# A change to a kernel

A Trainium2 kernel in raw Bass. Each change is traced through the code before it is run; then its result is given, and at the end why.

## The inputs

From the reference program:

~~~python
D_MODEL = 1024
BATCH = 1
SEQ = 256
DEPTH = 2
GRID_W = 64
CTX_LEN = 256
EPS = 1e-6
ROPE_THETA = 10000.0
NEG = -1e30
HEAD_DIM = 64
BLOCK = 128
WINDOW = 128
FOURIER_DIM = D_MODEL // 2
FOURIER_GROUPS = 4
FOURIER_GROUP_DIM = FOURIER_DIM // FOURIER_GROUPS
WIN_HEADS = (D_MODEL // 2) // HEAD_DIM
WIN_KV_HEADS = WIN_HEADS // 4
MIX_IN_DIM = FOURIER_DIM + (WIN_HEADS + 2 * WIN_KV_HEADS) * HEAD_DIM
DIFF_HEADS = D_MODEL // (2 * HEAD_DIM)
FFN_DIM = 2816
N_EXPERTS = 8
TOP_K = 2
EXPERT_DIM = 7 * D_MODEL // 2
kernel_name = "hybrid_fourier_window_diffattn_moe_dit"
_drawn_inputs = setup_inputs
def setup_inputs(seed: int = 0) -> dict:
    key = jax.random.key(seed)
    ks = jax.random.split(key, 20)
    n_even = (DEPTH + 1) // 2
    n_odd = DEPTH // 2
    f32 = jnp.float32
    def w(k, shape, fan_in, gain=1.0):
        return jax.random.normal(k, shape, f32) * (gain * fan_in ** -0.5)
    return {
        "x": jax.random.normal(ks[0], (BATCH, SEQ, D_MODEL), f32),
        "c": jax.random.normal(ks[1], (BATCH, D_MODEL), f32),
        "ctx": jax.random.normal(ks[2], (BATCH, CTX_LEN, D_MODEL), f32),
        "c_ctx": jax.random.normal(ks[3], (D_MODEL,), f32),
        "ada_w": w(ks[4], (DEPTH, D_MODEL, 6 * D_MODEL), D_MODEL, 0.5),
        "ada_b": 0.01 * jax.random.normal(ks[5], (DEPTH, 6 * D_MODEL), f32),
        "norm_g": 1.0 + 0.01 * jax.random.normal(ks[6], (DEPTH, 4, D_MODEL), f32),
        "mix_in_w": w(ks[7], (n_even, D_MODEL, MIX_IN_DIM), D_MODEL),
        "mix_out_w": w(ks[8], (n_even, D_MODEL, D_MODEL), D_MODEL),
        "win_sink": 0.5 * jax.random.normal(ks[9], (n_even, WIN_HEADS), f32),
        "diff_qkv_w": w(ks[10], (n_odd, D_MODEL, 3 * D_MODEL), D_MODEL),
        "diff_out_w": w(ks[11], (n_odd, D_MODEL, D_MODEL), D_MODEL),
        "diff_lambda": 0.1 * jax.random.normal(ks[12], (n_odd, 4, HEAD_DIM), f32),
        "diff_subln_g": 1.0 + 0.01 * jax.random.normal(ks[13], (n_odd, 2 * HEAD_DIM), f32),
        "ffn_in_w": w(ks[14], (n_even, D_MODEL, 2 * FFN_DIM), D_MODEL),
        "ffn_out_w": w(ks[15], (n_even, FFN_DIM, D_MODEL), FFN_DIM),
        "router_w": w(ks[16], (n_odd, D_MODEL, N_EXPERTS), D_MODEL),
        "expert_in_w": w(ks[17], (n_odd, N_EXPERTS, D_MODEL, 2 * EXPERT_DIM), D_MODEL),
        "expert_out_w": w(ks[18], (n_odd, N_EXPERTS, EXPERT_DIM, D_MODEL), EXPERT_DIM),
    }
def setup_inputs(seed=0):
    import zlib
    import numpy as np
    out = dict(_drawn_inputs(seed))
    spreads = {}
    factors = {'norm_g': 3.357, 'win_sink': 64.0, 'diff_subln_g': 26.904}
    for name, (base, spread) in spreads.items():
        noise = np.random.default_rng([zlib.crc32(name.encode()), seed]).standard_normal(out[name].shape)
        drawn = base * np.exp(spread * noise) if base else spread * noise
        out[name] = __import__('jax').numpy.asarray(drawn.astype(out[name].dtype))
    for name, factor in factors.items():
        out[name] = (out[name] * factor).astype(out[name].dtype)
    return out
~~~

## The kernel

This version passes the check below. Parts that the changes do not touch are left out, as marked.

~~~python
from contextlib import ExitStack
import math
import numpy as np
import concourse.bass as bass
from concourse import mybir
F32 = mybir.dt.float32
F32R = mybir.dt.float32r
I32 = mybir.dt.int32
BF16 = mybir.dt.bfloat16
ACT = mybir.ActivationFunctionType
ALU = mybir.AluOpType
AX_X = mybir.AxisListType.X
P = 128
D = 1024
DK = D // P
SEQ = 256
TILES = 4
XT = 2
# ... lines 19 to 23 left out
NE = 8
ED = 3584
CAP = 96
GROUP = 32
# ... lines 28 to 31 left out
SCALE = HD ** -0.5
LAM_INIT = 0.8 - 0.6 * math.exp(-0.3)
RAW = 6
SPL = 3
BLK = 2048
# ... lines 37 to 47 left out
BANKS = {CAP: (512,) * 5 + (128,), SMALL: (512,) * 3 + (256,)}
def upto(cap, bank):
    return {CAP: (1, 2, 3, 4, 5, 6), SMALL: (1, 2, 3, 6, 6, 6)}[cap][bank]
def pass_upto(cap, bank):
    return {CAP: (1, 2, 3, 4, 5), SMALL: (1, 2, 5)}[cap][bank]
TURN_ORDER = {CAP: (4, 5, 0, 1, 2, 3), SMALL: (0, 1, 2, 3)}
def turned_upto(cap, bank):
    return {CAP: {4: 1, 0: 2, 1: 3, 2: 4, 3: 5}, SMALL: {0: 1, 1: 2, 2: 3, 3: 5}}[cap][bank]
def kept_upto(cap, bank):
# ... lines 57 to 72 stand in the diff
def first_fetches():
    place = {b: s for s, b in enumerate([b for b in USES if b[0] != "O"][:IN_SLOTS] +
                                        [b for b in USES if b[0] == "O"][:OUT_SLOTS])}
    free = {s: USE_AT[b] for b, s in place.items()}
    fills, count, fetches = {b: 1 for b in place}, [1] * (IN_SLOTS + OUT_SLOTS), []
    for b in USES:
        if b in place:
            continue
        fits = [s for s in free if s < IN_SLOTS or b[0] == "O"]
# ... lines 82 to 90 left out
def capacity(rnd, e):
    return SMALL if rnd == 0 and e in SMALL_PLACES else CAP
# ... lines 93 to 100 left out
def sums_at(i, place):
# ... lines 102 to 105 left out
    at = 2 * (i - 6) + place - 1
# ... lines 107 to 112 left out
T_ID, T_TRI, T_ROPE, T_DFT = 0, 128, 384, 576
T_MOE = T_DFT + 1280
T_ALL = T_MOE + 128 * 3 + 16
def constant_tables():
# ... lines 117 to 122 left out
    for tile in range(XT):
        tok = tile * P + r
        for axis, pos in enumerate((tok // 64, tok % 64)):
            ang = (pos[:, None].astype(np.float32) * inv[None, :]).astype(np.float64)
            at = T_ROPE + tile * 32 + axis * 16
# ... lines 128 to 144 left out
def backbone(nc, x, c, ctx_in, c_ctx, ada_w, ada_b, norm_g, mix_in_w, mix_out_w, win_sink, diff_qkv_w,
# ... lines 146 to 150 left out
    RES = sb("residual", [P, TILES, D])
    ID = sb("ident", [P, P])
    CST = sb("cond_stationary", [P, DK, 32])
# ... lines 154 to 162 left out
    RSTD = sb("rstd", [P, 16])
# ... lines 164 to 168 left out
    SUMS = sb("row_sums", [P, 4])
# ... lines 170 to 172 left out
    GSUB = sb("subln_col", [P, 2])
# ... lines 174 to 176 left out
    ORD = sb("order", [1, NE], I32)
# ... lines 178 to 188 left out
    PA = sb("pos_assign", [P, NE + 1, 2, XT])
    CUR = sb("cur_pa", [P, 2, XT])
    def area(*specs):
        with ExitStack() as s:
            return [s.enter_context(nc.sbuf_tensor(n, sh, dt)) for n, sh, dt in specs]
    R0 = RAW * BLK
    W0 = 2 * SPL * BLK + 8192
    WRAW, WHI, WLO, HT, WORK, MODB, T2 = area(
        ("w_raw", [P, RAW, BLK], F32), ("w_hi", [P, SPL, BLK], F32R), ("w_lo", [P, SPL, BLK], F32R),
        ("h_t", [P, 2, DK, 512], F32R), ("work", [P, 12288], F32), ("mod_buf", [P, 1536], F32), ("tables", [P, 512], F32))
    _, ASP = area(("pad_a", [P, R0 + W0 + 12288], F32), ("act_split", [P, 2, 2, 512], F32R))
# ... lines 200 to 217 stand in the diff
        n = int(np.prod(dims))
        v = WORK[:, off:off + n]
        if len(dims) == 1:
            return v
        names = "abcd"[:len(dims)]
        return v.rearrange(f"p ({' '.join(names)}) -> p {' '.join(names)}",
                           **{k: d for k, d in zip(names[1:], dims[1:])})
    F_N = work(0, TILES, 512)
    V0 = work(2048, TILES, P)
# ... lines 227 to 243 left out
    OA = work(10240, XT, D)
    ROT1 = MODB[:, 0:512]
    XN = {0: work(5120, TILES, D), 1: work(0, TILES, D), 2: work(4096, TILES, D)}
    TF = {0: work(0, 2, 512), 1: work(4096, 2, 512), 2: work(8192, 2, 512)}
    JUNK0 = work(1024, D)
    POST = {0: (work(5120, 2, D), work(7168, D), (work(8192, D), work(10240, D)), work(9216, D)),
            1: (work(0, 2, D), work(2048, D), (work(11264, D), work(10240, D)), work(3072, D)),
            2: (POST2[:, 0:1, :], POST2[:, 1, :], POST2[:, 2, :], POST2[:, 3, :]),
# ... lines 252 to 258 stand in the diff
    SINKU = SINK.rearrange("p (k j) -> p j k", k=2)
    TRI, ROPE = T2[:, 0:256], T2[:, 256:448]
    UPPER, ONES, IOTA, IOTA8 = TM[:, 0:P], TM[:, P:2 * P], TM[:, 2 * P:3 * P], TM[:, 3 * P:3 * P + 16]
    mod = nc.dram_tensor("mod_scratch", [2, 2, 6 * D], F32, kind="Internal").ap()
    ps = stack.enter_context(nc.psum_tensor("ps", [P, 8, 512], F32))
    PSF = ps.rearrange("p b n -> p (b n)")
    def sem(name):
        return stack.enter_context(nc.semaphore(name))
# ... lines 267 to 270 left out
    w_landed = [sem(f"w_landed{i}") for i in range(IN_SLOTS + OUT_SLOTS)]
# ... lines 272 to 347 left out
    v_even = sem("v_even")
    v_odd = sem("v_odd")
    lam_dve = sem("lam_dve")
    lam_exp = sem("lam_exp")
# ... lines 352 to 358 stand in the diff
    router_cols = sem("router_cols")
    bias_rdy = sem("bias_rdy")
    parts_rdy = sem("parts_rdy")
    parts_evac = sem("parts_evac")
    x_scaled = sem("x_scaled")
    counts_rdy = sem("counts_rdy")
    logits_rdy = sem("logits_rdy")
# ... lines 366 to 379 left out
    tr_bank = sem("tr_bank")
    actt_bank = sem("actt_bank")
    ptt_ready = sem("ptt_ready")
    pt_done = sem("pt_done")
    gate_done = sem("gate_done")
    y_hi = sem("y_hi")
    y_lo = sem("y_lo")
    comb_rdy = sem("comb_rdy")
    acc_done = sem("acc_done")
# ... lines 389 to 427 left out
    for n, (kind, i) in enumerate(raw_order):
        s = n % RAW
        total[s] += 16 * (len(blocks[i]) if kind == "w" else 1)
        if kind == "w":
            slot_w[i], land_w[i] = s, total[s]
        else:
            slot_a[i], land_a[i] = s, total[s]
# ... lines 435 to 440 stand in the diff
                return work(4096, ED)
            return work(0, ED) if s == KEEP else WMOE[:, at:at + ED]
        return (work(7680, BLK), WMOE[:, 22528:24576], XW[:])[s - IN_SLOTS]
    LATER_SLOTS = (0, 1, 2, 3)
    def nth(kind, i):
        return i + {"G": 0, "U": DK, "O": 2 * DK}[kind]
# ... lines 447 to 470 left out
    UNIT_BANK = {0: ((0, 1, 2, 3), (4, 5, 6, 7)), 1: ((0, 1, 2, 3), (4, 5, 6, 7)), 2: ((0, 1, 2, 3), (2, 3, 6, 7))}
    block = stack.enter_context(nc.Block())
    @block.sync
    def _(sp):
        sp.dma_start(MROW[0:8, 0, :], c[0].rearrange("(k p) -> k p", p=P)).then_inc(crow_in, 16)
        sp.dma_start(MROW[8:16, 0, :], c_ctx.rearrange("(k p) -> k p", p=P)).then_inc(crow_in, 16)
        sp.dma_start(ID[:], tables[:, T_ID:T_ID + P]).then_inc(crow_in, 16)
        for t in range(XT):
            sp.dma_start(RES[:, t, :], x[0, t * P:(t + 1) * P, :]).then_inc(x_in, 16)
        for n, (kind, i) in enumerate(raw_order):
            if n >= RAW:
                was, j = raw_order[n - RAW]
                if was == "w":
                    sp.wait_ge(lo_done, j + 1)
                elif j < PE_ADA:
                    sp.wait_ge(ada_used, j + 1)
                else:
                    sp.wait_ge(ada_added, j - PE_ADA + 1)
            slot = n % RAW
            if kind == "ada":
                sp.dma_start(WRAW[:, slot, :], ada_block(i)).then_inc(landed[slot], 16)
                continue
            for src, dims, p0, pn in blocks[i]:
                sp.dma_start(slot_view(slot, dims, p0, pn), src).then_inc(landed[slot], 16)
            if i == 0:
                for t in range(XT):
                    sp.dma_start(RES[:, XT + t, :], ctx_in[0, t * P:(t + 1) * P, :]).then_inc(ctx_in_sem, 16)
            if i == 2:
                sp.dma_start(T2[:, 0:448], tables[:, T_TRI:T_TRI + 448]).then_inc(tab_in, 16)
                sp.dma_start(DFT, tables[:, T_DFT:T_DFT + 1280]).then_inc(tab_in, 16)
                sp.dma_start(SINK[:], win_sink.broadcast_to([P, 8])).then_inc(tab_in, 16)
                sp.dma_start(GSUB[:, 0:1], diff_subln_g.rearrange("a p -> p a")).then_inc(small_in, 16)
                sp.dma_start(RW[:], router_w[0].rearrange("(k p) e -> p k e", p=P)).then_inc(small_in, 16)
        def fetch(rnd, kind, e, i, order=None):
            done = w_landed[moe_slot(rnd, kind, e, i)]
            w = moe_view(rnd, kind, e, i)
            place = order[e] if order else e
            if kind == "O":
                rows = expert_out_w[0, place, 256 * i:256 * i + 256, :]
                sp.dma_start(w, rows.rearrange("(p j) n -> p j n", j=2)).then_inc(done, 16)
            else:
                c0 = 0 if kind == "G" else ED
                sp.dma_start(w, expert_in_w[0, place, i * P:(i + 1) * P, c0:c0 + ED]).then_inc(done, 16)
        def experts(rnd):
            if rnd == 0:
                sp.wait_ge(lo_done, B_MOE - 4)
                fetch(0, "G", 0, 0)
                sp.wait_ge(lo_done, B_MOE - 2)
                fetch(0, "G", 0, 1)
                sp.wait_ge(scores, U0 + U1)
                fetch(0, "G", 0, 2)
                fetch(0, "O", 0, 0)
                sp.wait_ge(pv_done, U0 + U1)
                fetch(0, "G", 0, 4)
                sp.wait_ge(lo_done, B_MOE)
                fetch(0, "G", 0, 3)
                sp.wait_ge(used, B_MOE)
# ... lines 528 to 535 stand in the diff
                        sp.wait_ge(order_rdy, 1)
                        order += [sp.value_load(ORD[0:1, j:j + 1], min_val=0, max_val=NE - 1) for j in RANK_AT[1:]]
                    sp.wait_ge(used, B_MOE + after)
                    fetch(0, kind, e, i, order)
                return
            sp.wait_ge(used, moe_base(rnd))
            with sp.Fori(0, NE) as e:
                for kind in ("G", "U"):
                    for i in range(DK):
                        n = nth(kind, i)
                        sp.wait_ge(used, moe_base(rnd) + e * EB +
                                   (n - LATER_IN + 1 if n >= LATER_IN else 2 * DK - LATER_IN + n + 1 - EB))
                        fetch(rnd, kind, e, i)
                for i in range(ED // 256):
                    n = nth("O", i)
                    sp.wait_ge(used, moe_base(rnd) + e * EB +
# ... lines 552 to 554 left out
        sp.wait_ge(flag_rdy, 1)
        more = sp.value_load(CNT[0:1, 0:1], min_val=0, max_val=1)
        with sp.If(more > 0):
            for rnd in range(1, ROUNDS):
                experts(rnd)
            sp.wait_ge(over_rdy, XT)
        sp.end_ifs()
        for t in range(XT):
            sp.wait_ge(fin_rdy, t + 1)
            sp.dma_start(out[0, t * P:(t + 1) * P, :], POST[3][2][t]).then_inc(out_done, 16)
        sp.wait_ge(out_done, 16 * XT)
    @block.gpsimd
    def _(pool):
        def bias(g):
            for c_ in range(4):
                at = 2048 * (g % 3) + 512 * c_
                src = ada_b[g // 3:g // 3 + 1, at:at + 512].broadcast_to([2, 512])
                pool.dma_start(MT[32 * c_:32 * c_ + 2, g % 2, :], src).then_inc(bias_in[g % 2], 16)
        def store(g):
            pool.wait_ge(ada_out, g + 1)
            for c_ in range(4):
                at = 2048 * (g % 3) + 512 * c_
                pool.dma_start(mod[g // 3, :, at:at + 512],
                               MT[32 * c_:32 * c_ + 2, g % 2, :]).then_inc(mod_stored[g], 16)
# ... lines 579 to 589 left out
        def gate_rows(p):
            layer, piece, gi = [(0, 2, 1), (0, 5, 3), (1, 2, 1)][p]
            gb, ngb = POST[p][0], POST[p][1]
            for st in range(gb.shape[1]):
                src = mod[layer, st:st + 1, piece * D:(piece + 1) * D]
                pool.dma_start(gb[:, st, :], src.broadcast_to([P, D])).then_inc(gate_in, 16)
            pool.dma_start(ngb, norm_g[layer, gi:gi + 1, :].broadcast_to([P, D])).then_inc(gate_in, 16)
# ... lines 597 to 620 left out
        pool.dma_start(T2[:, 0:256], lam_row.broadcast_to([P, 256])).then_inc(lam_in, 16)
# ... lines 622 to 629 left out
    def _(act):
        at = [0]
        def hi_upto(n):
            for b in range(at[0], min(n, B_MOE)):
# ... lines 634 to 636 left out
                act.activation(WHI[:, b % SPL, :], WRAW[:, slot_w[b], :], ACT.Copy).then_inc(hi_done, 1)
            at[0] = max(at[0], n)
        squared = [0]
        def sqrt(c0, n, count=D, of=None):
            act.wait_ge(*(of or (sq_done, squared[0])))
            act.activation(STD[:, c0:c0 + n], SS[:, c0:c0 + n], ACT.Sqrt, bias=EPSC[:],
                           scale=1.0 / count).then_inc(std_ready, 1)
# ... lines 644 to 648 left out
        def norm_hi(s, st, ahead=None):
            for u in range(4):
# ... lines 651 to 654 left out
                act.activation(HT[:, 0, 2 * u:2 * u + 2, 256 * st:256 * st + 256],
                               TF[s][:, n % 2, :].rearrange("p (k t) -> p k t", k=2), ACT.Copy).then_inc(ht_hi, 1)
# ... lines 657 to 661 left out
        def xn(s, event_n, tiles):
            act.wait_ge(rstd_ready, event_n)
            for t in tiles:
                act.activation(XN[s][:, t, :], RES[:, t, :], ACT.Copy, scale=RSTD[:, 4 + t:5 + t]).then_inc(xn_ready, 1)
# ... lines 666 to 689 left out
        def act_hi_part(k):
# ... lines 691 to 695 left out
            act.activation(act_split(0, k), ACTF[:, k, :], ACT.Copy).then_inc(hidden_hi, 1)
# ... lines 697 to 700 left out
        act.activation(CST[:, :, 0:2], ps[:, 7, 0:16].rearrange("p (s k) -> p k s", s=2),
                       ACT.Copy).then_inc(cond_rdy, 1)
# ... lines 703 to 708 left out
        for h in range(2):
            act.activation(WHI[:, 0, 1024 * h:1024 * h + 1024], WRAW[:, slot_w[0], 1024 * h:1024 * h + 1024],
                           ACT.Copy).then_inc(hi_half if h == 0 else hi_done, 1)
        at[0] = 1
# ... lines 713 to 727 left out
        act.activation(F_N, ps[:, 0:4, :], ACT.Copy).then_inc(f_copied, 1)
# ... lines 729 to 737 left out
        act.activation(V0[:, 2:4, :], ps[:, 2:4, P:2 * P], ACT.Copy).then_inc(kv_ctx, 1)
        for n in range(9):
            if n < 8:
# ... lines 741 to 743 left out
                act.activation(AT0[:, n % 2, :], ps[:, 4 + n % 2, :], ACT.Copy).then_inc(at_ready, 1)
            if n >= 1:
                u = n - 1
                act.wait_ge(dft2, u + 1)
                act.activation(HT[:, 0, u % 4, 256 * (u // 4):256 * (u // 4) + 256], ps[:, Z_BANK[u % 2], 0:256],
                               ACT.Copy).then_inc(z_hi, 1)
        act.wait_ge(qk_tr, 1)
        act.activation(KT0, ps[:, 0, :], ACT.Copy).then_inc(qk_evac, 1)
        for j in range(4):
            act.wait_ge(qk_tr, j + 2)
            act.activation(QT0[:, j, :], ps[:, (j + 1) % 4, :], ACT.Copy).then_inc(qk_evac, 1)
        def exps0(u):
# ... lines 756 to 759 left out
            for kv in range(2):
                act.activation(PR0[:, p + kv, 0:nk], ps[:, p + kv, 0:nk], ACT.Exp, bias=NEGM[:, p + kv:p + kv + 1],
                               scale=SCALE, accum_out=SUMS[:, p + kv:p + kv + 1])
            act.activation(ES[:, p:p + 2], TS[:, p:p + 2], ACT.Exp).then_inc(exps, 1)
        def output0(u):
            t, j = u // 4, u % 4
            act.wait_ge(pv_done, u + 1)
            act.activation(HT[:, 0, 4 + j, t * P:t * P + P], ps[:, 6, 0:P], ACT.Copy).then_inc(z_hi, 1)
        exps0(0)
        exps0(1)
        for u in range(U0):
            nc_ = 4 if u < 8 else 2
            for kv in range(2):
# ... lines 773 to 775 left out
                act.activation(PTU[:, u % 2, kv, 0:nc_, :],
                               ps[:, 4 + kv, 0:nc_ * P].rearrange("p (c q) -> p c q", c=nc_),
                               ACT.Copy).then_inc(pt_even if kv == 0 else pt_odd, 1)
# ... lines 779 to 805 left out
        def nat_evac_q(n):
            act.wait_ge(nat_tr, n + 1)
            if n < 2:
                act.activation(QT1[:, 4 * n:4 * n + 4, :],
                               ps[:, 4 * n:4 * n + 2, :].rearrange("p b (j t) -> p (b j) t", j=2),
                               ACT.Copy).then_inc(nat_evac, 1)
            else:
                k0, b0, b2 = 4 * (n - 2), QKV_BANK[n][0], QKV_BANK[n][2]
                act.activation(KT1[:, k0:k0 + 2, :], ps[:, b0:b0 + 2, :], ACT.Copy)
                act.activation(KT1[:, k0 + 2:k0 + 4, :], ps[:, b2:b2 + 2, :], ACT.Copy).then_inc(nat_evac, 1)
        for n in range(6):
# ... lines 817 to 826 left out
            if n in (2, 3):
                act.wait_ge(nat_tr, n)
                b2 = QKV_BANK[n][2]
                act.activation(NAT[:, 2:4, :], ps[:, b2:b2 + 2, :], ACT.Copy).then_inc(nat_ctx, 1)
            if n >= 4:
                b0 = QKV_BANK[n][0]
                act.activation(V1[:, 0:2, 512 * (n - 4):512 * (n - 4) + 512], ps[:, b0:b0 + 2, :],
                               ACT.Copy).then_inc(v_even, 1)
# ... lines 835 to 851 left out
        def heads_hi(t):
            for b in range(2):
                act.wait_ge(o_tr, 2 * t + b + 1)
                act.activation(ZT[:, 0, 4 * b:4 * b + 4, P * t:P * t + P],
                               ps[:, HEAD_BANK[t] + b, :].rearrange("p (h q) -> p h q", h=4), ACT.Copy,
                               scale=GSUB[:, 1:2]).then_inc(z_hi, 1)
        exps1(0)
        exps1(1)
        for u in range(U1):
# ... lines 861 to 864 left out
            act.activation(PT2[:, p, :, :], ps[:, 4 + p, :].rearrange("p (c q) -> p c q", c=4),
                           ACT.Copy).then_inc(pt_even if p == 0 else pt_odd, 1)
# ... lines 867 to 881 left out
        def logit_parts(t):
            act.wait_ge(parts_rdy, t + 1)
            act.activation(PART[:, t, :], ps[:, 6, P * t:P * t + P], ACT.Copy).then_inc(parts_evac, 1)
# ... lines 885 to 888 left out
        for b in range(2):
            act.wait_ge(h_tr, b + 1)
            act.activation(HTF[:, 4 * b:4 * b + 4, 0:P], ps[:, 4 + b, :].rearrange("p (k t) -> p k t", k=4),
                           ACT.Copy).then_inc(h_evac, 1)
        logit_parts(0)
        for t in range(XT):
            act.wait_ge(post_done, 9 + t)
            square(RES[:, t, :], POST[2][3], 4 + t)
        sqrt(4, 2)
# ... lines 898 to 906 stand in the diff
            def hte(e, cap):
                g = NE * rnd + e
                for k in range(DK):
                    if k % 4 == 0:
                        act.wait_ge(gather_rdy, 2 * g + k // 4 + 1)
                    bank, at = gather_at(k)
                    act.activation(HTE[:, k, 0:cap], ps[:, bank, at * cap:(at + 1) * cap], ACT.Identity,
                                   bias=COL[:, k:k + 1], scale=ACOL[:, 0, k:k + 1]).then_inc(hte_ready, 1)
            def silu(e):
                g, cap = NE * rnd + e, capacity(rnd, e)
                for b, n in enumerate(BANKS[cap]):
                    if b + 1 < len(BANKS[cap]):
                        act.wait_ge(in_done, 10 * g + pass_upto(cap, b))
                    else:
# ... lines 921 to 940 stand in the diff
                    for p0, np_, bank, c0, nc_, q0, d0 in half:
                        ins = act.activation(YS[q0:q0 + np_, 0, d0:d0 + nc_], ps[p0:p0 + np_, bank, c0:c0 + nc_],
                                             ACT.Copy)
                    ins.then_inc(y_hi, 1)
            if rnd:
                with act.Fori(0, NE) as e:
                    hte(e, CAP)
                    silu(e)
                    transposed(e)
                    yhi(e)
                return
# ... lines 952 to 976 stand in the diff
                act.wait_ge(acc_done, 4 * NE * rounds - 1 + 2 * t)
                if t:
                    act.wait_ge(sq, 1)
                act.activation(POST[3][3], YACC[:, t, :], ACT.Square, accum_out=SS[:, 4 + t:5 + t]).then_inc(sq, 1)
            act.wait_ge(sq, XT)
            act.activation(STD[:, 4:4 + XT], SS[:, 4:4 + XT], ACT.Sqrt, bias=EPSC[:], scale=1.0 / D).then_inc(std, 1)
# ... lines 983 to 990 left out
    def _(pe):
        def mm(out_, l, r, first, last):
            return pe.matmul(out_, l, r, start=first, stop=last, skip_group_check=True)
# ... lines 994 to 1009 left out
        def norm_tr_stage(s, st):
# ... lines 1011 to 1016 left out
            for u in range(4):
                if st == 0 and u == 3 and s:
                    pe.wait_ge(cols_read, s + 1)
                bank = UNIT_BANK[s][st][u]
# ... lines 1021 to 1025 left out
        def linear(b, src, streams, banks, before=None, done=None, between=None):
# ... lines 1027 to 1080 left out
        for n in range(9):
# ... lines 1082 to 1090 left out
            if n >= 1:
# ... lines 1092 to 1099 left out
                mm(z, DFT[:, 1152:1280], AT0[:, u % 2, 256:512], False, True).then_inc(dft2, 1)
# ... lines 1101 to 1329 left out
        mm(ps[:, 7, 96:96 + NE], ONES, RBIAS[:, 0, :], True, True).then_inc(bias_rdy, 1)
# ... lines 1331 to 1335 left out
        fold(1).then_inc(logits_rdy, 1)
        pe.wait_ge(assign_rdy, 1)
        before, every = COUNT[:, 0, :], COUNT[:, 1, :]
        mm(ps[:, 5, 0:8], before, ASB[:, 0, :], True, True)
        mm(ps[:, 5, 8:16], before, ASB[:, 1, :], True, False)
# ... lines 1341 to 1347 stand in the diff
        def in_block(cap, k, w, hold, ended):
            first, last = k == 0, k == DK - 1
            for b, n in enumerate(BANKS[cap]):
                if first:
                    hold(b)
                for q in range(4):
                    if cap == SMALL:
                        tg, cols = q % 2, w[:, ED // 2 * (q // 2) + 512 * b:ED // 2 * (q // 2) + 512 * b + n]
                    elif b == 5:
                        tg, cols = 2, w[:, 3072 + 256 * (q // 2):3328 + 256 * (q // 2)].rearrange(
                            "p (d j) -> p j d", j=2)[:, q % 2, :]
                    elif q < 3:
                        tg, cols = q, w[:, 512 * b:512 * b + 512]
                    else:
                        tg, cols = b % 3, w[:, 2560 + 512 * (b // 3):3072 + 512 * (b // 3)]
                    ins = mm(ps[group(q), b, 0:n], HTE[:, k, group(tg)], cols, first, last)
# ... lines 1364 to 1366 left out
        def hidden(m, j, tg):
            c_, half = m // 2, m % 2
            if c_ < 5:
                tile, q = 4 * c_ + 2 * half + j, tg
# ... lines 1371 to 1382 stand in the diff
                last = m == 13 and j == 1
                for tg in range(3):
                    mm(ps[group(tg), 6, :], hidden(m, j, tg), w[:, j, 0:512], first, last)
                mm(ps[group(3), 6, :], hidden(m, j, 0), w[:, j, 512:1024], first, last)
                for n, (tg, c_) in enumerate(QUARTERS):
                    ins = mm(ps[group(n), 7, 0:256], hidden(m, j, tg),
                             w[:, j, 512 + 256 * c_:768 + 256 * c_], first, last)
            return ins
        def small_out_block(m, w):
            for j in range(2):
                first = m == 0 and j == 0
                last = m == 13 and j == 1
                for n in range(4):
                    c_, tg = n // 2, n % 2
# ... lines 1397 to 1399 left out
        def experts(rnd):
            def gather(e):
                g, cap = NE * rnd + e, capacity(rnd, e)
                pe.wait_ge(onehot_rdy, g + 1)
                if not isinstance(g, int) or g:
                    before = capacity(rnd, e - 1) if rnd == 0 else CAP
                    pe.wait_ge(pt_done, g)
                    pe.wait_ge(actt_bank, 6 * (g - 1) + (2 if before == CAP else 0))
# ... lines 1408 to 1421 stand in the diff
                g, cap = NE * rnd + e, capacity(rnd, e)
                def turn():
                    if not isinstance(g, int) or g:
                        pe.wait_ge(pt_done, g)
                    for t in range(XT):
                        ins = pe.transpose(ps[0:cap, 5, P * (t + 1):P * (t + 2)], ONEHOT[:, 0 if rnd else e % 2, t, 0:cap], ID[:])
                    ins.then_inc(ptt_ready, 1)
                banks = [b for b in TURN_ORDER[cap] if b < 5]
                for b in TURN_ORDER[cap]:
# ... lines 1431 to 1435 left out
                    if b < 5:
                        ins.then_inc(tr_bank, step(turned_upto, cap, banks, banks.index(b)))
# ... lines 1438 to 1442 left out
            def product(kind, e, i):
                g, cap = NE * rnd + e, capacity(rnd, e)
                if kind == "O":
                    if i == 0:
                        pe.wait_ge(actt_bank, 6 * g + 6)
                    return (out_block if cap == CAP else small_out_block)(i, weights(kind, e, i)).then_inc(used, 1)
                def hold(b):
                    if kind == "U":
                        pe.wait_ge(silu_bank, 6 * g + upto(cap, b))
                    elif b >= 4:
                        pe.wait_ge(hte_ready, DK * g + 4 * (b - 3))
                    elif not isinstance(g, int) or g:
                        pe.wait_ge(actt_bank, 6 * (g - 1) + kept_upto(capacity(rnd, e - 1) if rnd == 0 else CAP, b))
                def ended(b, ins):
                    ins.then_inc(in_done, pass_upto(cap, b) - (pass_upto(cap, b - 1) if b else 0))
                if kind == "G":
                    pe.wait_ge(hte_ready, DK * g + i + 1)
                in_block(cap, i, weights(kind, e, i), hold, ended).then_inc(used, 1)
            if rnd:
                with pe.Fori(0, NE) as e:
                    g = NE * rnd + e
                    pe.wait_ge(y_lo, 2 * g)
                    pe.wait_ge(acc_done, 4 * g + 1)
# ... lines 1466 to 1472 left out
                    pe.wait_ge(y_lo, 2 * g + 2)
                    pe.wait_ge(pt_done, g + 1)
                    for i in range(4):
                        combine(e, i, i)
                return
            gather(0)
            for kind in ("G", "U"):
                for k in range(DK):
                    product(kind, 0, k)
# ... lines 1482 to 1513 stand in the diff
                    for k in range(DK):
                        ins = mm(ps[:, 4 + k // 4, P * (k % 4):P * (k % 4) + P], ID[0:DK, k:k + 1].broadcast_to([DK, P]),
                                 MROW[0:DK, 0, :], True, True)
                    ins.then_inc(gate_spread, 1)
            pe.wait_ge(acc_done, 4 * NE - 3)
            for i in range(4):
                pe.wait_ge(y_lo, 2 * e + 1 + i % 2)
                combine(e, i, i)
# ... lines 1522 to 1529 left out
    def _(dve):
        at = [0]
        links = [0]
        def link(ins):
            links[0] += 1
            ins.then_inc(dve_chain, 1)
            dve.wait_ge(dve_chain, links[0])
# ... lines 1537 to 1614 left out
        def gated(p, t):
            gb, _, tmp, _ = POST[p]
            return dve.tensor_tensor(tmp[t % 2].rearrange("p (a b) -> p a b", a=2), ps[:, 2 * t:2 * t + 2, :],
                                     gb[:, t // 2, :].rearrange("p (a b) -> p a b", a=2), ALU.mult)
        def gated_product(t):
            gb, _, tmp, _ = POST[2]
# ... lines 1621 to 1695 left out
        def ctx_norm(u):
            if u == 3:
# ... lines 1698 to 1700 left out
                dve.tensor_scalar(XN[0][:, 3, :], RES[:, 3, :], RSTD[:, 7:8], None, ALU.mult).then_inc(xn_ready, 1)
# ... lines 1702 to 1758 left out
        def add_block(a):
# ... lines 1760 to 1762 left out
            for st, total_ in enumerate(ADA_SUM[g]):
                c_ = CST[:, k, st:st + 1]
# ... lines 1765 to 1877 left out
        link(dve.scalar_tensor_tensor(out=ACOL[:, 0, :], in0=COL[:, DK:2 * DK], scalar=1.0, in1=COL[:, 32:40],
                                      op0=ALU.add, op1=ALU.mult))
# ... lines 1880 to 1902 left out
        dve.sem_inc(x_scaled, 1)
# ... lines 1904 to 1909 left out
        dve.wait_ge(logits_rdy, 1)
# ... lines 1911 to 1913 left out
        def first_max(lg, m, i_, oh):
# ... lines 1915 to 1918 left out
            link(dve.tensor_tensor(oh, io8, i_.broadcast_to(wide), ALU.is_equal))
        first_max(L, M1, I1, O1)
        link(dve.scalar_tensor_tensor(out=L2, in0=O1, scalar=NEG, in1=L, op0=ALU.mult, op1=ALU.add))
        first_max(L2, M2, I2, O2)
        link(dve.tensor_tensor(ASB[:], O1, O2, ALU.add))
        dve.sem_inc(assign_rdy, 1)
# ... lines 1925 to 1930 stand in the diff
            dve.wait_ge(e_ready, 1)
            link(dve.tensor_scalar(GT, EX, 1.0, None, ALU.add))
            link(dve.reciprocal(GA, GT))
            link(dve.tensor_tensor(GB, GA, EX, ALU.mult))
            link(dve.tensor_tensor(EQ, O1, GA.broadcast_to(wide), ALU.mult))
            link(dve.tensor_tensor(CD, O2, GB.broadcast_to(wide), ALU.mult))
# ... lines 1937 to 1959 left out
        def experts(rnd):
            def onehot(src, e):
                g, cap, at = NE * rnd + e, capacity(rnd, e), 0 if rnd else e % 2
                if rnd or e >= 2:
                    dve.wait_ge(ptt_ready, g if rnd else g - 1)
                dve.tensor_copy(CUR[:], src).then_inc(cur_done, 1)
                dve.wait_ge(cur_done, g + rnd + 1)
                for t in range(XT):
# ... lines 1968 to 1973 stand in the diff
                    for p0, np_, bank, c0, nc_, q0, d0 in half:
                        ins = dve.tensor_tensor(YS[q0:q0 + np_, 1, d0:d0 + nc_], ps[p0:p0 + np_, bank, c0:c0 + nc_],
                                                YS[q0:q0 + np_, 0, d0:d0 + nc_].bitcast(F32), ALU.subtract)
                    ins.then_inc(y_lo, 1)
            def gate(e, place):
                dve.wait_ge(acc_done, 4 * (NE * rnd + e) + 1)
                dve.tensor_copy(GCUR[:], G9[:, :, bass.ds(place + 1, 1)]).then_inc(gate_done, 1)
                dve.wait_ge(gate_done, NE * rnd + e + 1)
            def accumulate(e, i, bank):
                g, (t, h) = NE * rnd + e, (i // 2, i % 2)
                dve.wait_ge(comb_rdy, 4 * g + i + 1)
                dve.wait_ge(acc_done, 4 * g + 1)
                o = YACC[:, t, 512 * h:512 * h + 512]
                dve.scalar_tensor_tensor(out=o, in0=ps[:, bank, :], scalar=GCUR[:, t, :], in1=o,
                                         op0=ALU.mult, op1=ALU.add).then_inc(acc_done, 1)
            def product(e):
                g, cap = NE * rnd + e, capacity(rnd, e)
                for b, n in enumerate(BANKS[cap]):
                    dve.wait_ge(silu_bank, 6 * g + upto(cap, b))
                    if b + 1 < len(BANKS[cap]):
                        dve.wait_ge(in_done, 10 * g + 5 + pass_upto(cap, b))
                    else:
                        dve.wait_ge(used, used_at(rnd, "U", e, DK - 1))
                    dve.tensor_tensor(sil(b, n), sil(b, n), ps[:, b, 0:n], ALU.mult).then_inc(
                        prod_bank, upto(cap, b) - (upto(cap, b - 1) if b else 0))
            def place_of(e):
                return PA[:, bass.ds(e, 1), :, :].rearrange("p o a t -> p (o a) t")
            if rnd:
                dve.wait_ge(gather_rdy, NE * rnd * 2)
                if rnd == 1:
                    less = RANK[:, 2, :].unsqueeze(2).broadcast_to([P, NE, XT])
                    dve.tensor_tensor(PA[:, 0:NE, 0, :], PA[:, 0:NE, 0, :], less, ALU.subtract).then_inc(caps_taken, 1)
                    dve.wait_ge(caps_taken, 1)
                dve.tensor_scalar(PA[:, :, 0, :], PA[:, :, 0, :], -float(CAP), None, ALU.add).then_inc(cur_done, 1)
                dve.wait_ge(cur_done, 9 * rnd)
# ... lines 2009 to 2014 stand in the diff
                        accumulate(e, i, i)
                dve.wait_ge(acc_done, 4 * NE * (rnd + 1) + 1)
                return
            onehot(PA[:, 0, :, :], 0)
            dve.wait_ge(counts_rdy, 1)
            expert_order()
            overflow_flag()
            expert_gates()
            dve.memset(YACC[:], 0.0).then_inc(acc_done, 1)
# ... lines 2024 to 2048 stand in the diff
        def finish(lk, sq, std, rdy):
            gb, _, tmp, _ = POST[3]
            dve.wait_ge(gate_kept, 2)
            for t in range(XT):
                lk(dve.tensor_tensor(tmp[t], YACC[:, t, :], gb[:, 0, :], ALU.mult))
            dve.wait_ge(sq, XT)
            rstd(4, 2, D, lk, (std, 1))
# ... lines 2056 to 2093 left out
~~~

## The check

Each version is built for the chip and then run in the instruction-level simulator with its race detector on. The run must end, and the outputs must be finite and agree with the reference within bounds. A version can fail by a data race, a semaphore race, a deadlock, NaN or inf, wrong values, a read of memory that it has not written, or a refusal by the build. The simulator fills memory that was never written with NaN and refuses most reads of bytes that still belong to an earlier tile.

## Change 1, to the kernel above

~~~diff
--- before.py
+++ after.py
@@ -57,16 +57,14 @@
     return {CAP: {4: 1, 5: 2, 0: 3, 1: 4, 2: 5, 3: 6}, SMALL: {0: 1, 1: 2, 2: 3, 3: 6}}[cap][bank]
 def step(count, cap, banks, i):
     return count(cap, banks[i]) - (count(cap, banks[i - 1]) if i else 0)
-LATE = 3
 def first_round():
     order = [("G", 0, k) for k in range(DK)] + [("U", 0, k) for k in range(DK)]
     for e in range(NE - 1):
-        ins = [("G", e + 1, k) for k in range(DK)] + [("U", e + 1, k) for k in range(DK)]
-        for i, b in enumerate(ins):
-            order += [b] + ([("O", e, i - LATE)] if i >= LATE else [])
-        order += [("O", e, m) for m in range(2 * DK - LATE, ED // 256)]
+        for k in range(DK - 1):
+            order += [("G", e + 1, k), ("O", e, 2 * k), ("O", e, 2 * k + 1)]
+        order += [("G", e + 1, DK - 1)] + [("U", e + 1, k) for k in range(DK)]
     return order + [("O", NE - 1, m) for m in range(ED // 256)]
-IN_SLOTS, OUT_SLOTS = 8, 3
+IN_SLOTS, OUT_SLOTS = 9, 3
 KEEP = 4
 USES = first_round()
 USE_AT = {b: n for n, b in enumerate(USES)}
@@ -200,18 +198,18 @@
     _, ZT, P1, PT1 = area(("pad_z", [P, R0 + W0 - 8192], F32), ("z_t1", [P, 2, DK, 256], F32R), ("p1", [P, 4, 512], F32),
                           ("pt1", [P, 4, 256], F32))
     _, POST2 = area(("pad_p", [P, R0 + W0 - 4096], F32), ("post2", [P, 4, D], F32))
-    (WMOE, HTE, YS, PTR, YACC, ONEHOT, ACT20, SIL5) = area(
+    (WMOE, HTE, YS, PTR, YACC, ONEHOT, SIL5) = area(
         ("w_moe", [P, R0 + 2 * SPL * BLK], F32), ("h_te", [P, DK, CAP], F32), ("y_split", [P, 2, D], F32R),
-        ("onehot_t", [P, 2, 2 * P], F32R), ("y_acc", [P, XT, D], F32), ("onehot", [P, 2, XT, CAP], F32),
-        ("act_t_end", [P, P], F32), ("silu_end", [P, P], F32))
+        ("onehot_t", [P, 2 * P], F32R), ("y_acc", [P, XT, D], F32), ("onehot", [P, 2, XT, CAP], F32),
+        ("silu_end", [P, P], F32))
     _, XW = area(("pad_x", [P, R0 + W0 - BLK], F32), ("w_extra", [P, BLK], F32))
-    _, HN = area(("pad_b", [P, R0 + W0 + 12288], F32), ("h_nat", [P, XT, D], F32))
+    _, WLATE, SIL34 = area(("pad_b", [P, R0 + W0 + 9728], F32), ("w_late", [P, ED], F32), ("silu_more", [P, 2, 512], F32))
     TM = RES[:, 2, 0:400]
     SIL = RES[:, 2:4, :].rearrange("p a b -> p (a b)")[:, 512:2048]
     def sil(bank, n=512):
         if bank < 3:
             return SIL[:, 512 * bank:512 * bank + n]
-        return SIL5[:] if bank == 5 else WMOE[:, (3584, 7680)[bank - 3]:(3584, 7680)[bank - 3] + n]
+        return SIL5[:] if bank == 5 else SIL34[:, bank - 3, 0:n]
     def act_split(part, k):
         return ASP[:, part, k, :] if k < 2 else HT[:, part, (k - 2) % 8, :]
     def work(off, *dims):
@@ -252,7 +250,6 @@
             3: (work(3072, 1, D), None, (work(0, D), work(1024, D)), work(2048, D))}
     HTF = work(10240, DK, 256)
     ARW = CST[:, :, 0:NE]
-    ACTT = work(9728, 2560)
     MT = MODB[:, 0:1024].rearrange("p (g n) -> p g n", g=2)
     PT2 = PT1.rearrange("p a b -> p (a b)").rearrange("p (u c q) -> p u c q", u=2, c=4)
     PTU = PT0.rearrange("p a b -> p (a b)").rearrange("p (u k c q) -> p u k c q", u=2, k=2, c=4)
@@ -352,7 +349,6 @@
     o_raw = sem("o_raw")
     o_norm = sem("o_norm")
     o_tr = sem("o_tr")
-    hn_done = sem("hn_done")
     h_tr = sem("h_tr")
     h_evac = sem("h_evac")
     h_evac_dve = sem("h_evac_dve")
@@ -435,6 +431,8 @@
     def moe_base(rnd):
         return B_MOE + NE * EB * rnd
     def slot_view_moe(s):
+        if s == IN_SLOTS - 1:
+            return WLATE[:]
         if s < IN_SLOTS:
             at = (8192, 0, -4096, 4096, -1, 11776, 15360, 18944)[s]
             if s == 2:
@@ -528,8 +526,10 @@
                 for k in range(5, DK):
                     fetch(0, "G", 0, k)
                 fetch(0, "O", 0, 1)
-                sp.wait_ge(hn_done, XT)
+                sp.wait_ge(x_scaled, 1)
                 fetch(0, "O", 0, 2)
+                sp.wait_ge(logits_rdy, 1)
+                fetch(0, "U", 0, 0)
                 order = [0]
                 for (kind, e, i), after in FETCHES:
                     if len(order) == 1 and e:
@@ -898,9 +898,6 @@
         act.wait_ge(h_tr, 4)
         act.activation(HTF[:, 4:8, P:2 * P], ps[:, 1, :].rearrange("p (k t) -> p k t", k=4), ACT.Copy).then_inc(h_evac, 1)
         logit_parts(1)
-        act.wait_ge(x_scaled, 1)
-        for t in range(XT):
-            act.activation(HN[:, t, :], RES[:, t, :], ACT.Copy, scale=RSTD[:, 4 + t:5 + t]).then_inc(hn_done, 1)
         act.wait_ge(d_ready, 1)
         act.activation(LG[:, 9, :, 0:1], LG[:, 9, :, 1:2], ACT.Exp).then_inc(e_ready, 1)
         def experts(rnd):
@@ -921,20 +918,13 @@
                         act.wait_ge(used, used_at(rnd, "G", e, DK - 1))
                     act.activation(sil(b, n), ps[:, b, 0:n], ACT.Silu).then_inc(
                         silu_bank, upto(cap, b) - (upto(cap, b - 1) if b else 0))
-            def turned(e):
-                cap = capacity(rnd, e)
-                act.wait_ge(ptt_ready, NE * rnd + e + 1)
-                act.activation(PTR[0:cap, 0 if rnd else e % 2, :], ps[0:cap, 5, P:3 * P], ACT.Copy).then_inc(pt_done, 1)
             def transposed(e):
                 g, cap = NE * rnd + e, capacity(rnd, e)
                 order = TURN_ORDER[cap]
                 for i, b in enumerate(order):
                     n = BANKS[cap][b]
                     act.wait_ge(*((ptt_ready, g + 1) if b == 5 else (tr_bank, 5 * g + turned_upto(cap, b))))
-                    act.activation(ACT20[:] if b == 5 else ACTT[:, 512 * b:512 * b + n], ps[:, b, 0:n],
-                                   ACT.Copy).then_inc(actt_bank, step(kept_upto, cap, order, i))
-                    if i == 1:
-                        turned(e)
+                    act.activation(sil(b, n), ps[:, b, 0:n], ACT.Copy).then_inc(actt_bank, step(kept_upto, cap, order, i))
             def yhi(e):
                 act.wait_ge(used, used_at(rnd, "O", e, ED // 256 - 1))
                 for half in PIECES[capacity(rnd, e)]:
@@ -952,25 +942,21 @@
             hte(0, CAP)
             silu(0)
             for e in range(NE):
-                if e == NE - 1:
-                    yhi(e - 1)
                 transposed(e)
                 if e == NE - 1:
                     break
                 hte(e + 1, capacity(0, e + 1))
-                if e:
-                    yhi(e - 1)
                 if e == 1:
                     act.wait_ge(flag_rdy, 1)
                     flag.append(act.value_load(CNT[0:1, 0:1], min_val=0, max_val=1))
                 silu(e + 1)
+                yhi(e)
             act.wait_ge(gate_spread, 1)
             for h in range(2):
                 act.activation(POST[3][0][:, 0, 512 * h:512 * h + 512], ps[:, 4 + h, :], ACT.Copy).then_inc(gate_kept, 1)
             yhi(NE - 1)
         flag = []
         experts(0)
-        act.wait_ge(hn_done, XT)
         act.activation(STD[:, 0:1], EPSC[:], ACT.Sqrt, bias=EPSC[:], scale=1.0 / D)
         def finish(rounds, sq, std):
             for t in range(XT):
@@ -1341,7 +1327,6 @@
         mm(ps[:, 5, 8:16], every, ASB[:, 0, :], False, True).then_inc(pos_rdy, 1)
         mm(ps[:, 7, 16:24], every, ASB[:, 0, :], True, False)
         mm(ps[:, 7, 16:24], every, ASB[:, 1, :], False, True).then_inc(counts_rdy, 1)
-        pe.wait_ge(hn_done, XT)
         QUARTERS = [(1, 0), (1, 1), (2, 0), (2, 1)]
         def group(tg):
             return slice(GROUP * tg, GROUP * tg + GROUP)
@@ -1371,12 +1356,14 @@
             elif c_ == 5 or tg < 2:
                 tile, q = 4 * (tg if c_ == 5 else 3 + tg) + 2 * half + j, 3
             else:
-                return ACT20[:, 32 * (2 * half + j):32 * (2 * half + j) + GROUP]
-            return ACTT[:, P * tile + 32 * q:P * tile + 32 * q + GROUP]
+                tile, q = 20, 2 * half + j
+            at = P * (tile % 4) + 32 * q
+            return sil(tile // 4)[:, at:at + GROUP]
         def small_hidden(m, j, tg):
             c_, x = m // 7, m % 7
-            at = P * (2 * x + j) + 32 * (2 * c_ + tg)
-            return ACTT[:, at:at + GROUP]
+            tile = 2 * x + j
+            at = P * (tile % 4) + 32 * (2 * c_ + tg)
+            return sil(tile // 4)[:, at:at + GROUP]
         def out_block(m, w):
             for j in range(2):
                 first = m == 0 and j == 0
@@ -1408,14 +1395,14 @@
                 for k in range(DK):
                     bank, at = gather_at(k)
                     for t in range(XT):
-                        ins = mm(ps[:, bank, at * cap:(at + 1) * cap], HN[:, t, k * P:(k + 1) * P],
+                        ins = mm(ps[:, bank, at * cap:(at + 1) * cap], RES[:, t, k * P:(k + 1) * P],
                                  ONEHOT[:, 0 if rnd else e % 2, t, 0:cap], t == 0, t == XT - 1)
                     if k % 4 == 3:
                         ins.then_inc(gather_rdy, 1)
             def combine(e, i, bank):
                 cap, (t, h) = capacity(rnd, e), (i // 2, i % 2)
                 for q in range(2):
-                    ins = mm(ps[:, bank, :], PTR[0:cap, 0 if rnd else e % 2, t * P:(t + 1) * P],
+                    ins = mm(ps[:, bank, :], PTR[0:cap, t * P:(t + 1) * P],
                              YS[0:cap, q, 512 * h:512 * h + 512], q == 0, q == 1)
                 ins.then_inc(comb_rdy, 1)
             def transposes(e):
@@ -1482,32 +1469,29 @@
             for e in range(NE - 1):
                 transposes(e)
                 gather(e + 1)
-                product("G", e + 1, 0)
-                product("G", e + 1, 1)
-                if e:
-                    pe.wait_ge(y_lo, 2 * e)
-                    combine(e - 1, 0, 6)
-                    combine(e - 1, 1, 7)
-                product("G", e + 1, 2)
-                if e:
-                    for i in range(2, 4):
-                        pe.wait_ge(acc_done, 4 * e - 5 + i + 1)
-                        combine(e - 1, i, 4 + i)
-                for i in range(LATE, 2 * DK):
-                    product(*(("G", e + 1, i) if i < DK else ("U", e + 1, i - DK)))
-                    if i == LATE:
+                for k in range(DK - 1):
+                    product("G", e + 1, k)
+                    if k == 0:
                         pe.wait_ge(acc_done, 4 * e + 1)
-                    product("O", e, i - LATE)
-                for m in range(2 * DK - LATE, ED // 256):
-                    product("O", e, m)
+                    product("O", e, 2 * k)
+                    product("O", e, 2 * k + 1)
+                product("G", e + 1, DK - 1)
+                for k in range(DK):
+                    product("U", e + 1, k)
+                    if k == 2:
+                        pe.wait_ge(y_lo, 2 * e + 2)
+                        pe.wait_ge(pt_done, e + 1)
+                        combine(e, 0, 6)
+                        combine(e, 1, 7)
+                    if k == 4:
+                        for i in range(2, 4):
+                            pe.wait_ge(acc_done, 4 * e - 1 + i + 1)
+                            combine(e, i, 4 + i)
             e = NE - 1
             transposes(e)
-            pe.wait_ge(y_lo, 2 * e)
+            pe.wait_ge(acc_done, 4 * e + 1)
             for m in range(ED // 256):
                 product("O", e, m)
-                if m == 1:
-                    for i in range(4):
-                        combine(e - 1, i, i)
                 if m == 3:
                     pe.wait_ge(gate_row, 1)
                     pe.wait_ge(pt_done, NE)
@@ -1925,6 +1909,8 @@
         link(dve.tensor_tensor(DF, M2, M1, ALU.subtract))
         dve.sem_inc(d_ready, 1)
         link(dve.tensor_tensor(PA[:, 0:NE, 1, :], O1.rearrange("p t e -> p e t"), O2.rearrange("p t e -> p e t"), ALU.add))
+        link(dve.tensor_tensor(PA[:, 0:NE, 1, :], PA[:, 0:NE, 1, :],
+                               RSTD[:, 4:4 + XT].unsqueeze(1).broadcast_to([P, NE, XT]), ALU.mult))
         dve.wait_ge(pos_rdy, 1)
         link(dve.tensor_copy(PA[:, 0:NE, 0, :], ps[:, 5, 0:16].rearrange("p (t e) -> p e t", t=2)))
         def expert_gates():
@@ -1968,6 +1954,10 @@
                     ins = dve.tensor_scalar(ONEHOT[:, at, t, 0:cap], IOTA[:, 0:cap], CUR[:, 0, t:t + 1],
                                             CUR[:, 1, t:t + 1], ALU.is_equal, ALU.mult)
                 ins.then_inc(onehot_rdy, 1)
+            def turned(e):
+                cap = capacity(rnd, e)
+                dve.wait_ge(ptt_ready, NE * rnd + e + 1)
+                dve.tensor_scalar(PTR[0:cap, :], ps[0:cap, 5, P:3 * P], 0.0, None, ALU.is_gt).then_inc(pt_done, 1)
             def ylo(e):
                 for h, half in enumerate(PIECES[capacity(rnd, e)]):
                     dve.wait_ge(y_hi, 2 * (NE * rnd + e) + h + 1)
@@ -2009,6 +1999,7 @@
                 with dve.Fori(0, NE) as e:
                     onehot(place_of(e), e)
                     product(e)
+                    turned(e)
                     ylo(e)
                     gate(e, e)
                     for i in range(4):
@@ -2024,25 +2015,23 @@
             order = [0] + [dve.value_load(ORD[0:1, j:j + 1], min_val=0, max_val=NE - 1) for j in RANK_AT[1:]]
             onehot(place_of(order[1]), 1)
             product(0)
+            def totals(e, banks):
+                ylo(e)
+                gate(e, order[e])
+                for i, bank in enumerate(banks):
+                    accumulate(e, i, bank)
             for e in range(NE - 1):
-                if e:
-                    ylo(e - 1)
-                    gate(e - 1, order[e - 1])
-                    for i in range(4):
-                        accumulate(e - 1, i, 6 + i % 2)
+                turned(e)
                 if e + 2 < NE:
                     onehot(place_of(order[e + 2]), e + 2)
                 if e == 1:
                     flag.append(dve.value_load(CNT[0:1, 0:1], min_val=0, max_val=1))
                     dve.wait_ge(last_gate_in, 32)
                     dve.tensor_tensor(MROW[0:DK, 0, :], MROW[0:DK, 0, :], MROW[0:DK, 1, :], ALU.mult).then_inc(gate_row, 1)
+                totals(e, (6, 7, 6, 7))
                 product(e + 1)
-            e = NE - 1
-            for x, bank in ((e - 1, 0), (e, 0)):
-                ylo(x)
-                gate(x, order[x])
-                for i in range(4):
-                    accumulate(x, i, i)
+            turned(NE - 1)
+            totals(NE - 1, range(4))
             dve.wait_ge(acc_done, 4 * NE + 1)
         flag = []
         experts(0)
~~~

### Trace

1. The hunks in order.
- `first_round`: new order of USES; `IN_SLOTS` 8 to 9.
- Areas: ACT20 and HN removed; PTR loses its double buffer; WLATE and SIL34 added over WORK, MODB, T2; `sil(3)`, `sil(4)` move to SIL34.
- ACTT and `hn_done` removed.
- `slot_view_moe`: slot 8 is WLATE.
- SP: O,0,2 waits `x_scaled`; new fetch U,0,0 after `logits_rdy`.
- ACT: HN copy removed; `turned` removed; `transposed` writes into `sil(b)`; `yhi(e)` follows `silu(e+1)`; `hn_done` wait removed.
- PE: `hn_done` wait removed; `hidden` reads `sil`; gather reads RES; combine reads single PTR; main loop reordered.
- DVE: PA scaled by RSTD; `turned` added; `totals` reordered.

2. Where does WLATE lie? R0 = 12288, W0 = 20480. HT starts at 24576 and WORK at 32768 = R0+W0. WLATE covers WORK[9728:12288] and MODB[0:1024]. SIL34 covers MODB[1024:1536] and T2[0:512]. The end is 13312+1024 = 14336 = 12288+1536+512, so nothing grows. Old HN covered MODB and T2 whole.

3. Slot assignment. The first nine non-O uses are G,0,0..7 and U,0,0, so U,0,0 takes slot 8 and its fetch is added by hand. The first three O blocks take slots 9 to 11, addressed by `s - IN_SLOTS`. `w_landed` and `count` size from the constants. O,0,2 lands in XW = HT's last 2048 words, which overlaps ZT and P1 areas only as before.

4. Is WLATE free at `logits_rdy`? It overlaps HTF = work(10240, 8, 256), read by the PE logit matmuls, which precede `fold(1).then_inc(logits_rdy, 1)`; matmuls complete in program order, as the Trainium skill's "TensorE: Matmul & The Clock Gate" states. It overlaps POST[1] tmp, OA and MT, all from earlier phases upstream of the logits. O,0,0 sits in work(7680, 2048), ending at 9728 exactly. The place of PART is left out.

5. The O,0,2 fetch wait. `hn_done` followed `x_scaled` plus ACT copies of RES; `x_scaled` itself follows rstd, which follows the squares whose junk output is POST2[:,3,:] = the last 1024 words before WORK, inside XW. `dve.sem_inc(x_scaled, 1)` comes after the sqrt chain that waits for those squares. The lines before it are left out; the printed ones raise no conflict.

6. Gather from raw RES. PE reads RES[:,0:2] after `onehot_rdy`, produced on DVE long after `post_done`. ONEHOT now carries RSTD of the token, so the gather gives normalised rows. RSTD[:,4:6] is written on DVE before `x_scaled`. PA[:,NE,1,:] is not scaled; its writer is left out. RES[:,0:2] is next written in `finish`, or not at all, after all gathers. `turned` restores 0/1 by `is_gt` 0, valid since RSTD is positive; the F32R output is engine-written as with YS on DVE. One PSUM input, legal.

7. SIL34 first write: `silu(0)` after G,0 products, after `hte_ready`, after gather; T2 tables (ROPE, lambda row) are long finished.

8. Main hazard: `sil(b)` now holds both silu products and the transposed activations. `transposed(e)` writes `sil(b)` after `tr_bank`, signalled by the PE transposes that read `sil`. For CAP the order is 4,5,0,1,2,3. Do the transposes into bank b read only `sil(b)`? Bank 5 waits on `ptt_ready`, signalled by `turn()`, whose position relative to the bank 5 transpose is left out (lines 1431 to 1435 and 1438 to 1442). The old ACT20 copy read ps bank 5 under that wait, so the transpose of SIL5 precedes `turn()` in PE order, and the write-after-read is closed by the same wait. The mapping tile//4 to bank matches the old ACTT offset 512*b.

9. Does `silu(e+1)` overwrite `sil(b)` while O,e still reads it? `silu` bank b waits `in_done` at `10*g + pass_upto`, signalled in the last G block (k = 7). New PE order: O,e,0..13 all issue inside k = 0..6, before G,e+1,7. In-order completion closes it. USES matches: 7×3 + 1 + 8 = 30 per expert. Later rounds run G, U, transposes, O, combine in sequence, with the loop top waiting on `y_lo` and `acc_done`.

10. Deadlock walk, expert e. ACT: transposed(e), hte(e+1), silu(e+1), yhi(e). PE gather(e+1) waits `pt_done >= e+1`: DVE `turned(e)` waits `ptt_ready e+1`, given in transposes(e). DVE reaches it after `product(e)`, which transposes need. `onehot_rdy e+2` was issued an iteration earlier. O,e,0 waits `actt_bank 6e+6` and `acc_done 4e+1`, given by totals(e-1), before product(e). U,e+1,0 holds on `silu_bank`. At k = 2, `y_lo 2e+2` needs yhi(e), after silu(e+1), which needs only G. DVE totals(e) precedes product(e+1), which needs U k = 7; combines come at k = 2 and 4. For e = 0, i = 2 the wait is `acc_done >= 2`: memset plus accumulate 0, freeing bank 6; i = 3 waits 3. At e = 1 ACT waits `flag_rdy`, given early on DVE. No cycle.

11. Banks. Combine into banks 6 and 7 waits `y_lo 2e+2`, after both yhi and ylo reads. yhi half 1 on ACT and ylo half 0 on DVE overlap as before. `turned` on DVE reads bank 5 columns 128:384 after `ptt_ready`, while ACT `transposed` reads ps[:,5,0:128] after the same `ptt_ready g+1` for CAP experts. Are they ordered? Before, both were on ACT in sequence (`if i == 1: turned(e)`). Now ACT waits for bank 4's copy, then `ptt_ready`; DVE waits only `ptt_ready`. No semaphore links the two. The Trainium skill's "PSUM — Partial Sum Buffer" says a ScalarE read and a VectorE read of one bank and quadrant collide even on disjoint columns. Partitions 0:96 are shared. Expert 0 has capacity CAP, so this pair arises at once, unordered.

12. Other bank 5 users. Gather(e+1) waits `pt_done` and `actt_bank +2`; G's `hold(5)` waits `hte_ready`, downstream of gather. `gate_spread` waits `pt_done NE`. These close.

13. PTR single buffer. `turned(e+1)` writes PTR after accumulate(e, 3) waited `comb_rdy 4e+4` on DVE. YS: yhi(e+1) follows O,e+1,13, after the combines in PE order. Last expert: final combine reads PTR behind `y_lo`, which DVE issues after `turned(7)`, and PE waited `pt_done NE` at m = 3. Closed.

14. Last expert: O,7 waits `acc_done 29`, freeing banks 6, 7; `acc_done 4*NE-3` = 29 still holds; combines use banks 0..3, freed by `actt_bank`.

15. Weighing. Counts, ordering and values close everywhere except step 11: the DVE read and ACT read of bank 5 at expert 0, both released by `ptt_ready >= 1`. No byte is shared and both are reads, so only a bank-level rule catches it. The forecast is a PSUM bank conflict, with a pass as the next likeliest outcome.

Verdict before the run: it fails with a data race (chance of passing: 35 in 100).

### Result

The version failed with a data race.

~~~text
PsumBankConflict: PSUM bank conflict (core 0): Activation READ(ps) and the earlier DVE READ(ps) both use PSUM bank 5, partitions 0-31, and nothing orders them: the earlier instruction is DVE instruction #678 and engine Activation is only synchronized with DVE instructions through #677.
Prior Instruction I-15591 : DVE TensorScalarPtr wait:S[ptt_ready]>=1 out=[dt.float32r@onehot_t_set:[[256, 96], [1, 256]]] in=[dt.float32@ps_set+2688:[[4096, 96], [1, 256]], 0] op0=AluOpType.is_gt reverse0=False op1=AluOpType.bypass reverse1=False apply_transpose=False is_tensor_scalar_addr=False is_scalar_tensor_tensor=False is_tensor_tensor_scan=False negate_second_output=False  update:S[pt_done]++1
Current Instruction I-3207 : ACT Activation wait:S[ptt_ready]>=1 out=[dt.float32@silu_end_set:[[128, 128], [1, 128]]] in=[dt.float32@ps_set+2560:[[4096, 128], [1, 128]], 0, 1, 0] func=ActivationFunctionType.Copy  update:S[actt_bank]++1
~~~

## Trying a fix

Step 11 found it: DVE #678 is `turned(0)` reading bank 5 from offset 2688, ACT I-3207 is the `silu_end` copy from 2560, both on `ptt_ready` >= 1. The bank 5 copy needs `turned` finished, which `pt_done` >= g + 1 reports, in every round.

~~~diff
--- before.py
+++ after.py
@@ -924,5 +924,5 @@
                 for i, b in enumerate(order):
                     n = BANKS[cap][b]
-                    act.wait_ge(*((ptt_ready, g + 1) if b == 5 else (tr_bank, 5 * g + turned_upto(cap, b))))
+                    act.wait_ge(*((pt_done, g + 1) if b == 5 else (tr_bank, 5 * g + turned_upto(cap, b))))
                     act.activation(sil(b, n), ps[:, b, 0:n], ACT.Copy).then_inc(actt_bank, step(kept_upto, cap, order, i))
             def yhi(e):
~~~

`turned` waits for `ptt_ready` and increments `pt_done` on completion, so the new wait orders both the DVE read and the PE reads of `SIL5` before the ACT copy. DVE reaches `turned` after `product(e)`, which the transposes already need, so no cycle appears. No count or space changes. The risk is a second fault in the large reordering, perhaps in left-out slot or position code. Chance of passing: 77 in 100.

The patched version passed the check.

The pass confirms the added order in the simulator, on a version not run on a chip. It is a cure: the ScalarE copy now starts after the VectorE read has completed. What goes is the overlap of those two reads, and for CAP experts the ScalarE copies of banks 0 to 3 queue behind the wait too. The reverse order, `turned` waiting on `actt_bank`, would also serve for CAP experts. No part of the change is undone. That the PE reads of `SIL5` come before `turn()`, and that the transposes wait for `product(e)`, rest on left-out lines of `transposes`.

## Why change 1 failed

The deciding rule is in the Trainium skill's "PSUM — Partial Sum Buffer": two engines on one bank and quadrant collide, reads against reads and disjoint columns included. Before the change both reads were ScalarE instructions on one queue (`if i == 1: turned(e)`).

By that page a chip would be harmed when the reads overlap: a `PSUM_COLLISION` status and wrong data for the readers, in a smaller share for smaller footprints, and near the edge of the overlap wrong data even without the status (not run on a chip).

The trace in hindsight. Step 11 decided it. One aside in step 3 is false: XW spans words 30720 to 32768, so it overlaps PT1 (30720 to 31744) and `POST2[:, 2:4, :]`, not ZT (24576 to 28672) or P1 (28672 to 30720); this had no bearing on the fault. The result settles the doubt of step 15: the checker does flag a read against a read on disjoint columns of one bank. The patched version passes in the simulator with only that wait changed, which supports the closures of steps 8 to 10 and 12 to 14 there. Steps 4 (place of PART), 5 (lines before `x_scaled`), 6 (writer of `PA[:, NE, 1, :]`) and 8 (place of `turn()` among the transposes) rested on left-out lines.

To carry over. When a PSUM read is moved from ScalarE to VectorE or the reverse, list every access by another engine to that bank and quadrant, whichever semaphore releases it. Each such pair must be ordered by completion, directly or through a chain of waits, even when both are reads of disjoint columns.
